# A change to a kernel

A Trainium2 kernel in raw Bass. Each change is traced through the code before it is run; then its result is given, and at the end why.

## The inputs

From the reference program:

~~~python
D_MODEL = 1024
BATCH = 1
SEQ = 512
DEPTH = 1
MEM_LEN = 256
RET_HEADS = 4
RET_HEAD_DIM = 128
RET_WIDTH = RET_HEADS * RET_HEAD_DIM
DIFF_HEADS = 4
DIFF_HALF_DIM = 64
DIFF_V_DIM = 2 * DIFF_HALF_DIM
DIFF_WIDTH = DIFF_HEADS * DIFF_V_DIM
MIX_WIDTH = RET_WIDTH + DIFF_WIDTH
IN_COLS = 4 * RET_WIDTH + 3 * DIFF_WIDTH
MEM_HEADS = 4
MEM_HEAD_DIM = D_MODEL // MEM_HEADS
D_FF = 2816
CHUNK = 128
Q_BLOCK = 128
EPS = 1e-6
NEG_BIG = -1e30
NEG_INF = -1e30
BIG = 1e30
NSA_HEADS = 16
NSA_GROUPS = 4
NSA_HPG = NSA_HEADS // NSA_GROUPS
NSA_DH = 64
NSA_SCALE = NSA_DH ** -0.5
CMP_BLOCK = 32
CMP_STRIDE = 16
CMP_HIDDEN = 128
SEL_BLOCK = 64
SEL_TOPK = 16
N_LOCAL_FORCED = 2
WINDOW = 512
SEL_QBLOCK = 32
WIN_QBLOCK = 128
ML_HEADS = 4
ML_DH = 128
ML_CHUNK = 64
CONV_WIDTH = 4
MEM_DH = 128
MEM_SCALE = MEM_DH ** -0.5
D_FF_2 = -(-8 * D_MODEL // (3 * 256)) * 256
N_BRANCH = 3
NSA_Q = NSA_HEADS * NSA_DH
NSA_KV = NSA_GROUPS * NSA_DH
ML_W = ML_HEADS * ML_DH
def setup_inputs(seed=0):
    out = dict(first_inputs(seed))
    for name, value in second_inputs(seed + 1).items():
        if name != "x":
            out[name + "_2"] = value
    return out
def setup_inputs(seed=0):
    import zlib
    import numpy as np
    out = dict(_drawn_inputs(seed))
    spreads = {}
    factors = {'norm_ffn1': 3.304,
     'ret_norm': 5.545,
     'diff_q_norm': 4.184,
     'diff_k_norm': 4.155,
     'diff_norm': 3.497,
     'norm_mem_q': 8.0,
     'norm_mem_kv': 8.0,
     'mem_q_norm': 8.0,
     'mem_k_norm': 8.0,
     'norm_ffn2': 6.054,
     'cmp_pe_k_2': 64.0,
     'ml_conv_b_2': 28.545,
     'g_mem_2': 5.377,
     'cmp_w1_k_2': 5.018,
     'cmp_w2_k_2': 5.064,
     'cmp_pe_v_2': 8.0,
     'ml_head_g_2': 8.0}
    for name, (base, spread) in spreads.items():
        noise = np.random.default_rng([zlib.crc32(name.encode()), seed]).standard_normal(out[name].shape)
        drawn = base * np.exp(spread * noise) if base else spread * noise
        out[name] = __import__('jax').numpy.asarray(drawn.astype(out[name].dtype))
    for name, factor in factors.items():
        out[name] = (out[name] * factor).astype(out[name].dtype)
    return out
~~~

## The kernel

This version passes the check below. Parts that the changes do not touch are left out, as marked.

~~~python
from contextlib import ExitStack, contextmanager
import numpy as np
import concourse.bass as bass
from concourse import mybir
F32 = mybir.dt.float32
F32R = mybir.dt.float32r
ACT = mybir.ActivationFunctionType
ALU = mybir.AluOpType
AX = mybir.AxisListType
P = 128
D = 1024
T = 512
M = 256
KD = D // P
TT = T // P
# ... lines 16 to 20 left out
HEADS = 4
CMP_L, CMP_S, CMP_N = 32, 16, 31
GATE_COLS = 56
GROUPS = 4
LAM_INIT = 0.2
SLOTS = 6
RING = 4
CHUNKS = (4, 7, 4, 7)
EARLY = ((6, (0, 1)), (4, (2, 3)), (1, ()))
# ... lines 30 to 38 left out
K_ID, K_ONE, K_BLK = 0, 128, 256
K_BASE = 384
K_CAUS = 0
K_CAUST = 512
K_CUM = 1024
K_CADD = 1536
K_CMUL = K_CADD + TT * CMP_N
NTAB = K_CMUL + TT * CMP_N
# ... lines 47 to 60 left out
MIX = dict(products=36, splits=36, highs=36, free0=8, free1=8, free2=7, free3=2, free4=25, free5=25, free6=17, free7=9,
           strips=4, decays=4, scores=48, stats=17, spreads=16, sqs=16, rcp=16, rinv=16, normed=16, negmax=16, exps=32,
           dve=71, probs=16, turned=16, outs=8, gated=3, cats=4, hhis=KD, hlos=KD, plows=3, xs=8, squares=KD, sums=KD - 1,
           cleared=1)
NORM_Q, NORM_K, NORM_D, NORM_R = (0, 3, 7, 11), (1, 5, 9, 13), (2, 6, 10, 14), (4, 8, 12, 15)
LATE = (0, 1, 2, 4, 5, 6)
KV1 = dict(products=16, pieces=2, free0=2, free1=2, free2=2, free3=2, free4=1, free5=1, free6=1, free7=1, sqs=1, rcp=1, rinv=1,
           turned=1, dve=2)
# ... lines 69 to 80 stand in the diff
          free5=2, outs=1, turned=1, free6=1, free7=1, sqs=1, stats=1, free3=1, rcp=1, rinv=1, cats=1)
KV2 = dict(products=8, free0=1, free1=1, free4=1, free5=1)
MEM2 = dict(products=4, splits=4, highs=4, free0=2, free1=2, scores=8, free4=4, free5=4, negmax=8, dve=16, probs=8,
            turned=8, free6=8, outs=4, free7=4)
MERGE = dict(products=6, splits=3, highs=3, free0=3, free1=3, dve=2)
STREAM = [
# ... lines 87 to 93 stand in the diff
def slots_used(panels):
    return panels if panels <= SLOTS else RING
def slot_loads(events):
# ... lines 97 to 102 left out
        self.turn, self.events = None, {}
    def at(self, name, more=0):
        value = self.base.get(name, 0) + more
        if self.turn is not None and self.events.get(name, 0):
            value = self.turn * self.events[name] + value
        return value
    def past(self, events, turns=1):
        for name, k in events.items():
            self.base[name] = self.base.get(name, 0) + k * turns
        for slot, k in slot_loads(events):
            self.base[f"loads{slot}"] = self.base.get(f"loads{slot}", 0) + k * turns
    @contextmanager
    def turns(self, engine, turns, events):
        with engine.Fori(0, turns) as i:
            self.turn = i
            self.events = {**events, **{f"loads{s}": k for s, k in slot_loads(events)}}
            yield i
        self.turn, self.events = None, {}
        self.past(events, turns)
def build(nc, xT, memT, mem2T, par, con, tab, headtab, w8, w7, w4, gatew, cmpw1, cmpw2, outT):
    with ExitStack() as ctx:
        def sb(name, *shape):
            return ctx.enter_context(nc.sbuf_tensor(name, [P, *shape], F32))
        def sbr(name, *shape):
            return ctx.enter_context(nc.sbuf_tensor(name, [P, *shape], F32R))
        def sem(name):
            return ctx.enter_context(nc.semaphore(name))
        bank = [ctx.enter_context(nc.psum_tensor(f"bank{b}", [P, 512], F32)) for b in range(8)]
        x = sb("x", KD, T)
        hhi, hlo = sbr("hhi", KD, T), sbr("hlo", KD, T)
        hid = sb("hid", KF, T)
# ... lines 134 to 137 left out
        slot = [sb(f"slot{s}", KD, P) for s in range(RING)]
        slot += [hid[:, t:t + 2, :].rearrange("p a (b c) -> p (a b) c", c=P) for t in (16, 20)]
        parts = [sbr(f"parts{s}", 2, KD, P) for s in range(2)]
        params = sb("params", NPAR)
        consts = sb("consts", K_BASE)
        tables = sb("tables", NTAB)
        gate_w = sb("gate_w", KD, GATE_COLS)
        w2 = sb("w2", P + 64)
        ssum = sb("ssum", T)
        var = sb("var", T)
        rinv = sb("rinv", T)
        silu = sb("silu", 3, T)
        qs = sb("qs", 2, T)
        ks = sb("ks", 2, T)
        vs = sb("vs", T)
        PT = sb("PT", TT, T)
        sc = sb("sc", 2, T)
        ex = sb("ex", 3, T)
# ... lines 156 to 168 stand in the diff
        w1c = big[:, :].rearrange("p (l h) -> p l h", l=CMP_L)
        sq = sc
        xp = ex[:, :, :].rearrange("p a t -> p (a t)")[:, 0:2 * (T + 3)].rearrange("p (c t) -> p c t", c=2)
# ... lines 172 to 174 left out
        PTc = o_sb[:, 1, :]
        exs = [ex[:, 0, :], ex[:, 1, :], ex[:, 2, :], o_sb[:, 0, :]]
        kvc = hid[:, 8:13, :]
        PTs = (PT, hid[:, 8:12, :])
        scs = (sc[:, 0, :], sc[:, 1, :], hid[:, 12, :], hid[:, 13, :])
        kc_all = hid[:, 15, 0:GROUPS * CMP_N]
# ... lines 181 to 183 left out
        vb_all = hid[:, 16:18, :].rearrange("p a (b c) -> p (a b) c", c=2 * P)
# ... lines 185 to 198 left out
        ident, ones, blocks64 = consts[:, K_ID:K_ID + P], consts[:, K_ONE:K_ONE + P], consts[:, K_BLK:K_BLK + P]
        negmax, esum = lanes[:, 0:2], lanes[:, 4:8]
        negmax4, maxs4, vsum = lanes[:, 0:4], lanes[:, 20:24], lanes[:, 24:40]
        ms, root_ms = hp[:, 0:8], hp[:, 8:16]
        nlam, dn_gain, rsm = lanes[:, 8:9], lanes[:, 9:10], lanes[:, 10:14]
        pebias = lanes[:, 14:16]
        le = lanes[:, 16:18]
        lprod = lanes[:, 18:20]
# ... lines 207 to 213 stand in the diff
        tables_loaded = sem("tables_loaded")
        mem_loaded = sem("mem_loaded")
        cmp_loaded = sem("cmp_loaded")
        loaded = [sem(f"slot{s}_loaded") for s in range(SLOTS)]
        strips = sem("head_strip_loaded")
        twins = sem("key_twins_copied")
        decays = sem("decay_strip_loaded")
        stored = sem("stored")
        free = [sem(f"bank{b}_free") for b in range(8)]
        products = sem("panel_products")
        stats = sem("sums_over_partitions")
        scores = sem("scores_made")
        turned = sem("probs_turned")
        outs = sem("attention_out")
# ... lines 228 to 236 left out
        h32s = sem("h_tiles")
        hlos = sem("h_low_parts")
        xs = sem("x_tiles")
# ... lines 240 to 245 stand in the diff
        dves = sem("vector_steps")
        rinvs = sem("inverse_rms")
        squares = sem("squares")
        sqs = sem("head_squares")
        hhis = sem("h_high_parts")
        exps = sem("exponentials")
        convs = sem("conv_silus")
        acts = sem("scalar_steps")
        sums = sem("square_sums")
        cleared = sem("sum_cleared")
        highs = sem("panel_high_parts")
        splits = sem("panels_split")
        heads = sem("head_tables")
        zeros_set = sem("zeros_set")
        block = ctx.enter_context(nc.Block())
        @block.sync
        def _(sp):
# ... lines 263 to 266 left out
            for phase, (turns, events, ktiles) in enumerate(STREAM):
# ... lines 268 to 283 left out
                if events is KV2 or events is MEM2:
                    for p in range(events["products"]):
# ... lines 286 to 294 left out
                        sp.dma_start(dst, src).then_inc(loaded[p % RING], 16)
                    panel[8] += 12 if events is MEM2 else 0
                    before = RING
                    n.past(events)
                    continue
                if events is MEMA:
                    for p in range(16):
                        sp.wait_ge(products, n.at("products", p + 1 - RING))
                        src = w8[panel[8] + (6 * (p // 2) + 2 + p % 2 if p < 8 else 16 + p)]
                        sp.dma_start(slot[p % RING][:, :, :], src).then_inc(loaded[p % RING], 16)
                    panel[8] += 32
# ... lines 306 to 311 stand in the diff
                        sp.wait_ge(products, n.at("products", p + 1 - RING))
                        dst, i, d = slot[p % RING][:, :, :], (p - 8) // 5, (p - 8) % 5
                        if p < 8:
                            step = 4 if p < 4 else 3
                            first_v = at + 2 + (0 if p < 4 else 16)
                            src = w8[first_v:first_v + 3 * step + 1:step, :, 2 * (p % 4):2 * (p % 4) + 2, :]
                            src = src.rearrange("h p k c -> p h (k c)")
                            dst = dst.rearrange("p (h k) c -> p h (k c)", h=HEADS)
                        elif p < 28:
                            src = w8[at + (16 + 3 * i + d if d < 2 else 4 * i + (0, 1, 3)[d - 2])]
# ... lines 322 to 334 left out
                with n.turns(sp, turns - first, events) as i:
                    for j, k in enumerate(ktiles):
# ... lines 337 to 340 left out
                        sp.dma_start(slot[s][:, 0:k, :], src).then_inc(loaded[s], 16)
                for k in per:
                    panel[k] += per[k] * (turns - first)
                before = c
            n.past(ADD_Z_LAST)
            done = TOTAL["xs"] - KD
            for k in range(KD):
                sp.wait_ge(xs, done + k + 1)
                sp.dma_start(outT[k], x[:, k, :]).then_inc(stored, 16)
            sp.wait_ge(stored, 16 * KD)
# ... lines 351 to 359 stand in the diff
            def add_square(k, parity, width=T):
                pool.wait_ge(squares, n.at("squares", k + 1))
                pool.wait_ge(sums, n.at("sums", k))
                pool.tensor_tensor(ssum[:, 0:width], ssum[:, 0:width], sq[:, parity, 0:width],
                                   ALU.add).then_inc(sums, 1)
# ... lines 365 to 369 left out
            def split(nth, j, product=None, kt=KD, load=1):
                if product != "act":
                    pool.wait_ge(loaded[j], 16 * n.at(f"loads{j}", load))
                    pool.wait_ge(products, n.at("products", product))
                w, (high, low) = slot[j][:, 0:kt, :], (parts[nth % 2][:, c, 0:kt, :] for c in range(2))
                if product != "act":
                    pool.tensor_tensor(high, w, nought.unsqueeze(2).to_broadcast([P, KD, P]), ALU.add).then_inc(highs, 1)
                pool.wait_ge(highs, n.at("highs", nth + 1))
                pool.tensor_tensor(low, w, high.bitcast(F32), ALU.subtract).then_inc(splits, 1)
            def split_turns(turns, events, panels, last=None, between=None):
                with n.turns(pool, turns, events) as i:
                    for nth, j in enumerate(panels):
                        split(nth, j, "act" if last is None else last[nth] if nth < 2 else panels[nth - 2] + 1)
                        if nth == 1 and between is not None:
                            between(i)
# ... lines 385 to 435 left out
            for a in range(3):
                pool.wait_ge(hhis, n.at("hhis", a + 4))
                pool.tensor_tensor(hlo[:, a + 3, :], hid[:, a + 3, :], hhi[:, a + 3, :].bitcast(F32),
                                   ALU.subtract).then_inc(plows, 1)
            clear_sum(0)
            pool.wait_ge(cleared, n.at("cleared", 1))
            for p in range(10, 16):
                split(p, p % RING, "act")
                add_square(p - 10, p % 2)
            add_square(6, 0)
            n.past(MEMA)
            n.past(NORM)
# ... lines 448 to 469 stand in the diff
                split(p, p, p - 1)
            n.past(MEM2)
            split_turns(KD, MERGE, (0, 2, 4))
# ... lines 473 to 477 left out
        def _(pe):
# ... lines 479 to 491 left out
            def h_panel(nth, out, stationary_tokens=False, ready=None, between=None, moving=(hhi, hlo),
                        kt=KD, start=True, stop=True):
                high, low = (parts[nth % 2][:, c, :, :] for c in range(2))
                mhi, mlo = moving
                pe.wait_ge(splits, n.at("splits", nth + 1))
                if stationary_tokens:
                    for t in range(TT):
                        tokens = slice(t * P, (t + 1) * P)
                        if t >= 1 and between is not None:
                            between(t)
                        for k in range(KD):
                            pe.matmul(out(t), mhi[:, k, tokens], high[:, k, :], start=(k == 0), stop=False)
                            pe.matmul(out(t), mhi[:, k, tokens], low[:, k, :], start=False, stop=False)
                            mm = pe.matmul(out(t), mlo[:, k, tokens], high[:, k, :], start=False, stop=(k == KD - 1))
                else:
                    for k in range(kt):
                        if ready is not None:
                            pe.wait_ge(hhis, ready - kt + k + 1)
                        pe.matmul(out, high[:, k, :], mhi[:, k, :], start=(start and k == 0), stop=False)
                        pe.matmul(out, low[:, k, :], mhi[:, k, :], start=False, stop=False)
                    if between is not None:
                        between()
                    for k in range(kt):
                        if ready is not None:
                            pe.wait_ge(hlos, ready - kt + k + 1)
                        mm = pe.matmul(out, high[:, k, :], mlo[:, k, :], start=False, stop=(stop and k == kt - 1))
                mm.then_inc(products, 1)
            def emptied(b, more=0):
                pe.wait_ge(free[b], n.at(f"free{b}", more))
# ... lines 521 to 551 left out
                    tile_columns(k, events.get("free3", 0))
# ... lines 553 to 1020 left out
                tile_columns(k, RESCALE["free3"])
# ... lines 1022 to 1074 left out
            for row, b, done in ((slice(0, 64), 3, stats), (slice(64, P), 6, turned)):
# ... lines 1076 to 1080 left out
                mm.then_inc(done, 1)
            emptied(3, 1)
            pe.matmul(bank[3][:, 0:GROUPS * CMP_N], w2[:, 0:P], hidk, start=True, stop=True).then_inc(stats, 1)
            emptied(6, 1)
            for g in range(GROUPS):
                mm = pe.matmul(bank[6][:, 64 * g:64 * (g + 1)], hidv[:, g, :, :].rearrange("p a b -> p (a b)"),
# ... lines 1087 to 1162 stand in the diff
                scores_of(s, [ident[0:4, s % 4:s % 4 + 1].to_broadcast([4, P])],
                          [rows[0:4, 1 if s < 4 else 3, :]], T)
            n.past(SPREAD)
# ... lines 1166 to 1266 left out
        def _(act):
# ... lines 1268 to 1294 left out
            def copy(out, source, b, scale=1.0):
                act.activation(out, source, ACT.Copy, scale=scale).then_inc(free[b], 1)
# ... lines 1297 to 1623 left out
            act.activation(pebias[:, 0:1], bank[3][:, bias_at:bias_at + 1], ACT.Copy).then_inc(acts, 1)
            act.wait_ge(acts, n.at("acts", 1))
            act.activation(hidk, bank[3][:, 0:all_n], ACT.Silu, bias=pebias[:, 0:1]).then_inc(free[3], 1)
            act.wait_ge(turned, n.at("turned", 1))
            act.activation(pebias[:, 1:2], bank[6][:, bias_at:bias_at + 1], ACT.Copy).then_inc(acts, 1)
            act.wait_ge(acts, n.at("acts", 2))
            act.wait_ge(dves, n.at("dve", 2))
            for a in range(4):
                mm = act.activation(hidv[:, :, a, 0:CMP_N], bank[6][:, 0:all_n].rearrange("p (g b) -> p g b", g=GROUPS),
                                    ACT.Silu, bias=pebias[:, 1:2])
            mm.then_inc(free[6], 1)
# ... lines 1635 to 1687 stand in the diff
                     -1.0 if s < 4 else 1.0)
            n.past(SPREAD)
            act.wait_ge(pads, 1)
            with n.turns(act, HEADS, ML):
# ... lines 1692 to 1694 left out
                for c, dst in ((0, qs), (1, ks)):
                    act.wait_ge(dves, n.at("dve", 4 * c + 4))
                    act.activation(dst[:, 0, :], o_sb[:, c, :], ACT.Silu, bias=hp[:, 8 + c:9 + c]).then_inc(convs, 1)
# ... lines 1698 to 1753 left out
        def _(dve):
# ... lines 1755 to 1843 left out
            def normalise(k, width, gate=None, d_more=0, e_more=0, buffers=(ex[:, 0, :], ex[:, 1, :], ex[:, 2, :])):
                r = rsm[:, k % len(buffers):k % len(buffers) + 1]
                total = esum[:, k % len(buffers):k % len(buffers) + 1]
                dve.wait_ge(exps, n.at("exps", e_more + k + 1))
                dve.reciprocal(r, total).then_inc(dves, 1)
                dve.wait_ge(dves, n.at("dve", d_more + k + 1))
                e = buffers[k % len(buffers)][:, 0:width]
                if gate is None:
                    dve.tensor_scalar(e, e, r, None, ALU.mult).then_inc(probs, 1)
                else:
                    dve.tensor_scalar(e, e, r, gate, ALU.mult, ALU.mult).then_inc(probs, 1)
# ... lines 1855 to 1873 left out
            def step(instruction):
                instruction.then_inc(dves, 1)
                done[0] += 1
                return done[0]
# ... lines 1878 to 2070 left out
            dve.tensor_copy(kvc[:, GROUPS, 0:CMP_L], params[:, C_PE:C_PE + CMP_L]).then_inc(dves, 1)
# ... lines 2072 to 2074 left out
            dve.wait_ge(turned, n.at("turned", 2))
            for a in range(4):
                rows_a, at = slice(32 * a, 32 * a + 32), a // 2 * P + 64 * (a % 2)
                last = dve.tensor_copy(vb_all[rows_a, :, at:at + 64],
# ... lines 2079 to 2141 stand in the diff
            with n.turns(dve, HEADS, ML) as i:
                dve.tensor_scalar(hp[:, 12:16], acol[:, bass.ds(i, 1), :].rearrange("p a t -> p (a t)"), 1.0, None,
                                  ALU.mult)
                dve.tensor_scalar(hp[:, 0:C_HEADN], params[:, bass.ds(C_HEAD + i * C_HEADN, C_HEADN)], 1.0, None,
                                  ALU.mult).then_inc(heads, 1)
                dve.wait_ge(heads, n.at("heads", 1))
# ... lines 2148 to 2218 left out
TOTAL = {"xs": 1 + 2 * KD + 3 * KD}
# ... lines 2220 to 2255 left out
    def cols(start, width=P):
        return slice(start, start + width)
    def two(a, b, width=64):
        return _np.r_[a:a + width, b:b + width]
    w8, w7, w4 = [], [], []
# ... lines 2261 to 2286 left out
    w8.extend(_panels(_np, win, [two(kv(0, g), kv(1, g)) for g in range(GROUPS)]))
# ... lines 2288 to 2343 left out
~~~

## The check

Each version is built for the chip and then run in the instruction-level simulator with its race detector on. The run must end, and the outputs must be finite and agree with the reference within bounds. A version can fail by a data race, a semaphore race, a deadlock, NaN or inf, wrong values, a read of memory that it has not written, or a refusal by the build. The simulator fills memory that was never written with NaN and refuses most reads of bytes that still belong to an earlier tile.

## Change 1, to the kernel above

~~~diff
--- before.py
+++ after.py
@@ -69,12 +69,17 @@
 MEMA = dict(products=16, splits=16, highs=16, free0=4, free1=4, free2=4, free4=4, free5=4, free6=8, free7=4, stats=4,
             spreads=4, sqs=4, rcp=4, rinv=4, normed=4, scores=8, negmax=8, dve=20, probs=8, turned=8, outs=8, hhis=KD,
             hlos=KD, plows=3, xs=8, squares=KD, sums=KD - 1, cleared=1)
-NJ = 32
 CMP = dict(products=4, splits=4, highs=4, free0=2, free1=2, dve=2, acts=2, stats=2, free3=2, turned=2, free6=2)
-NP = NJ // 2
-NSA = dict(products=4, splits=4, highs=4, free0=1, free1=1, free2=1, free3=1 + NP, heads=1, twins=1,
-           scores=8 + NJ, free4=4 + NP, free5=4 + NP, cmps=4, exps=4 + NJ,
-           dve=20 + NJ, probs=4 + NJ, turned=4 + NJ, free6=4 + NP, outs=2, free7=2)
+STEPS = 16 * GROUPS
+QUARTERS = STEPS // 4
+NSA = dict(products=16, splits=16, highs=16, free0=7, free1=7, free2=9, free3=STEPS, free4=STEPS + GROUPS,
+           free5=STEPS + GROUPS, free6=STEPS, free7=5, twins=GROUPS, cscores=2 * GROUPS, cmps=GROUPS, cexps=GROUPS,
+           cprobs=GROUPS, cturned=GROUPS, scores=2 * STEPS, exps=2 * STEPS, probs=2 * STEPS, turned=2 * STEPS, outs=8,
+           dve=5 * GROUPS + STEPS)
+FILL = [(6, 0)] + [(3, 2 + (p < 2)) for p in range(12)] + [(4, 0)]
+V_FILL = [(8, 8)] * 4 + [(12, 0), (0, 0)] + [(5, 4)] * 8
+def earlier(c):
+    return c // 2 if c < 3 else (c + 1) // 2 + (c + 1) % 2
 GATES = dict(outs=1, free7=1, gates=1, acts=5, free2=1, dve=4, stats=2, free3=2, turned=1, free6=1)
 SPREAD = dict(scores=8, free4=4, free5=4)
 ML = dict(products=4, splits=4, highs=4, free0=2, free1=1, free2=1, heads=1, dve=15, convs=2, exps=4, scores=4, free4=2,
@@ -87,7 +92,7 @@
     (KF // 2, FFN_UP, [8] * 4), (1, FFN_DOWN, [k for k in CHUNKS for _ in range(KD)]),
     (1, KV1, [8] * 16), (1, MIX, [8] * 36), (1, MEMA, [8] * 16),
     (KF // 2, FFN_UP, [8] * 4), (1, FFN_DOWN, [k for k in CHUNKS for _ in range(KD)]),
-    (1, KV2, [8] * 8), (1, CMP, [8] * 4), (GROUPS, NSA, [8] * 4), (HEADS, ML, [8] * 4), (1, MEM2, [8] * 4),
+    (1, KV2, [8] * 8), (1, CMP, [8] * 4), (1, NSA, [8] * 16), (HEADS, ML, [8] * 4), (1, MEM2, [8] * 4),
     (KD, MERGE, [8, 8, 8, 4, 8, 4]), (1, OUT_Z, [8] * 8),
     (KF // 2, FFN_UP, [8] * 4), (1, FFN_DOWN, [k for k in CHUNKS for _ in range(KD)]),
 ]
@@ -156,13 +161,9 @@
         lanes = sb("lanes", 64)
         hp = sb("hp", 16)
         gates = sb("gates", TT, 48)
-        ggate = sb("ggate", TT, 12)
         ifp = sb("ifp", TT, 8)
         lf = sb("lf", 4, TT, 4)
         acol = sb("acol", HEADS, TT)
-        kc2 = sb("kc2", CMP_N)
-        vb = sb("vb", 2, P)
-        pc = sb("pc", 4, 32)
         o_sb = sb("o_sb", 2, T)
         big8 = big[:, :].rearrange("p (k t) -> p k t", k=KD)
         stores = [(bigr[:, 0:4, :], bigr[:, 4:8, :]), (hhi, hlo)]
@@ -207,7 +208,12 @@
         maxs = lanes[:, 20:22]
         nought = lanes[:, 53:54]
         least = lanes[:, 56:60]
-        cmx, csum, cgate = lanes[:, 24:28], lanes[:, 28:32], lanes[:, 32:36]
+        cmx, csum = lanes[:, 24:40], hp[:, 0:16]
+        q_of = (qs, big8[:, 4:6, :], qs, big8[:, 4:6, :])
+        k_of = (ks, big8[:, 6:8, :], ks, big8[:, 6:8, :])
+        v_sparse = big8[:, 0:TT, :]
+        c16, e16, pc16 = (t[:, :].rearrange("p (a n) -> p a n", n=32)[:, :, 0:CMP_N] for t in (var, rinv, ssum))
+        kc_of = kc_all.rearrange("p (g b) -> p g b", g=GROUPS)
         x_loaded = sem("x_loaded")
         params_loaded = sem("params_loaded")
         consts_loaded = sem("consts_loaded")
@@ -240,6 +246,10 @@
         negmaxs = sem("negated_maxima")
         probs = sem("probabilities")
         cmps = sem("shifted_compressed_scores")
+        cscores = sem("compressed_scores")
+        cexps = sem("compressed_exponentials")
+        cprobs = sem("compressed_probabilities")
+        cturned = sem("compressed_turned")
         cats = sem("head_outputs")
         mems = sem("memory_normed")
         pads = sem("padding_zeroed")
@@ -306,6 +316,22 @@
                     before = RING
                     n.past(events)
                     continue
+                if events is NSA:
+                    for p in range(16):
+                        sp.wait_ge(products, n.at("products", p + 1 - RING))
+                        dst = slot[p % RING][:, :, :]
+                        if 3 <= p < 7:
+                            first_v = panel[8] + 3
+                            src = w8[first_v:first_v + 13:4, :, 2 * (p - 3):2 * (p - 3) + 2, :].rearrange("h p k c -> p h (k c)")
+                            dst = dst.rearrange("p (h k) c -> p h (k c)", h=GROUPS)
+                        else:
+                            c = p if p < 3 else p - 4
+                            src = w8[panel[8] + 4 * (c // 3) + c % 3]
+                        sp.dma_start(dst, src).then_inc(loaded[p % RING], 16)
+                    panel[8] += 16
+                    before = RING
+                    n.past(events)
+                    continue
                 if events is MIX:
                     at = panel[8]
                     for p in range(36):
@@ -351,9 +377,7 @@
         @block.gpsimd
         def _(pool):
             n = Counts()
-            for z in (pc[:, :, :], nought):
-                last = pool.memset(z, 0.0)
-            last.then_inc(zeros_set, 1)
+            pool.memset(nought, 0.0)
             def clear_sum(stat):
                 pool.wait_ge(stats, n.at("stats", stat))
                 pool.memset(ssum[:, :], 0.0).then_inc(cleared, 1)
@@ -448,22 +472,16 @@
             ffn(True)
             n.past(RESCALE)
             n.past(NORM)
+            pool.wait_ge(stats, n.at("stats"))
+            pool.memset(ssum[:, :], 0.0).then_inc(zeros_set, 1)
             n.past(KV2)
             n.past(GATES)
             for j in range(4):
                 split(j, j, j - 1 if j >= 2 else -KV2["products"])
             n.past(CMP)
-            pool.wait_ge(free[3], n.at("free3"))
-            pool.wait_ge(free[6], n.at("free6"))
-            def group_gates(i):
-                pool.wait_ge(outs, n.at("outs"))
-                pool.wait_ge(probs, n.at("probs"))
-                pool.wait_ge(acts, n.at("acts"))
-                pool.tensor_copy(kc2[:, :], kc_all.rearrange("p (g b) -> p g b", g=GROUPS)[:, bass.ds(i, 1), :].rearrange("p a b -> p (a b)"))
-                pool.tensor_copy(vb[:, :, :].rearrange("p a b -> p (a b)"),
-                                 vb_all[:, bass.ds(i, 1), :].rearrange("p a b -> p (a b)"))
-                pool.tensor_copy(ggate[:, :, :], gates[:, :, bass.ds(i * 12, 12)]).then_inc(heads, 1)
-            split_turns(GROUPS, NSA, range(4), (-1, 0), group_gates)
+            for p in range(16):
+                split(p, p % RING, p - 1, load=1 + p // RING)
+            n.past(NSA)
             n.past(SPREAD)
             split_turns(HEADS, ML, range(4), (0, 0))
             for p in range(HEADS):
@@ -1087,76 +1105,120 @@
                                w2[:, P:P + 64], start=True, stop=True)
             mm.then_inc(turned, 1)
             n.past(CMP)
-            def compressed_scores(i):
+            def sparse_panel(c, a, b):
+                p, out = c if c < 3 else c + 4, bank[c % 2][:, :]
+                high, low = (parts[p % 2][:, part, :, :] for part in range(2))
+                if a == 0:
+                    pe.wait_ge(splits, n.at("splits", p + 1))
+                    emptied(c % 2, earlier(c))
+                for m in range(a, b):
+                    k = m // 2 if m < 16 else m - 16
+                    mm = pe.matmul(out, (low if m < 16 and m % 2 else high)[:, k, :], (hhi if m < 16 else hlo)[:, k, :],
+                                   start=(m == 0), stop=(m == 23))
+                if b == 24:
+                    mm.then_inc(products, 1)
+            def sparse_values(q, a, b):
+                high, low = (parts[(3 + q) % 2][:, part, :, :] for part in range(2))
+                if a == 0:
+                    pe.wait_ge(splits, n.at("splits", 3 + q + 1))
+                for m in range(a, b):
+                    t, j = (m // 4, m // 2 % 2) if m < 16 else ((m - 16) // 2, m % 2)
+                    at = (0, 1, 2, 7)[t]
+                    if q == 0 and m < 16 and m % 4 == 0:
+                        emptied(at, (2, 1, 0, 0)[t])
+                    out = bank[at][:, :].rearrange("p (h c) -> p h c", h=GROUPS)
+                    mm = pe.matmul(out, (hhi if m < 16 else hlo)[:, 2 * q + j, t * P:(t + 1) * P],
+                                   (low if m < 16 and m % 2 else high)[:, j::2, :],
+                                   start=(q == 0 and m < 16 and m % 4 == 0), stop=(q == 3 and m >= 16 and j == 1))
+                if b == 24:
+                    mm.then_inc(products, 1)
+            def woven(first, count, piece):
+                while count:
+                    p, a = divmod(first, 24)
+                    b = min(24, a + count)
+                    piece(p, a, b)
+                    first, count = first + b - a, count - (b - a)
+            def compressed_scores(g):
+                for odd in range(2):
+                    emptied((3 * g + odd) % 2, earlier(3 * g + odd) + 1)
+                    emptied(4 + odd, 17 * g)
+                emptied(3, 16 * g)
+                for t in range(TT):
+                    for pair in range(2):
+                        for odd in range(2):
+                            half, at = slice(64 * odd, 64 * odd + 64), (2 * t + pair) * 32
+                            mm = pe.matmul(bank[4 + odd][:, at:at + CMP_N], q_of[g][half, pair, t * P:(t + 1) * P],
+                                           kc_of[half, g, :], start=True, stop=True)
+                            if t == TT - 1 and pair == 1:
+                                mm.then_inc(cscores, 1)
+            def turn_compressed(g):
+                pe.wait_ge(cprobs, n.at("cprobs", g + 1))
+                emptied(2, 1 + 2 * g)
+                for t in range(TT):
+                    mm = pe.transpose(bank[2][:, t * P:(t + 1) * P], ssum[:, t * P:(t + 1) * P], ident)
+                mm.then_inc(cturned, 1)
+            def sparse_scores(s):
+                g, pair, br, row = s // 16, s // 8 % 2, s // 4 % 2, s % 4
+                if s % 16 == 0:
+                    pe.wait_ge(twins, 32 * n.at("twins", g + 1))
                 for odd in range(2):
                     half = slice(64 * odd, 64 * odd + 64)
-                    emptied(4 + odd, i)
-                    for p in range(2):
-                        mm = pe.matmul(bank[4 + odd][:, p * 32:p * 32 + CMP_N], qs[half, p, i * P:(i + 1) * P],
-                                       kc2[half, :], start=True, stop=True)
-                    mm.then_inc(scores, 1)
-            def turn_compressed(i):
-                pe.wait_ge(probs, n.at("probs", i + 1))
-                emptied(6, i)
-                pe.transpose(bank[6][:, 0:P], pc[:, :, :].rearrange("p a b -> p (a b)"), ident).then_inc(turned, 1)
-            def first_compressed():
-                emptied(0, 1)
-                emptied(1, 1)
-                pe.wait_ge(heads, n.at("heads", 1))
-                compressed_scores(0)
-            def next_compressed(t):
-                turn_compressed(t - 1)
-                if t + 1 < TT:
-                    compressed_scores(t + 1)
-            with n.turns(pe, GROUPS, NSA):
-                emptied(0)
-                h_panel(0, bank[0][:, :])
-                emptied(1)
-                h_panel(1, bank[1][:, :])
-                emptied(3)
-                h_panel(2, bank[3][:, :], between=first_compressed)
-                compressed_scores(1)
-                emptied(2)
-                h_panel(3, lambda t: bank[2][:, t * P:(t + 1) * P], True, between=next_compressed)
-                emptied(3, 1)
-                pe.wait_ge(twins, 32 * n.at("twins", 1))
-                for p in range(NP + 3):
-                    if p == 1:
-                        turn_compressed(TT - 1)
-                    if p < NP:
-                        pair, br, i = p // 8, p // 4 % 2, p % 4
-                        emptied(4, 4 + p)
-                        emptied(5, 4 + p)
-                        for odd in range(2):
-                            half = slice(64 * odd, 64 * odd + 64)
-                            pe.matmul(bank[4 + odd][:, 0:(i + 1) * P], qs[half, pair, i * P:(i + 1) * P],
-                                      ks[half, br, 0:(i + 1) * P], start=True, stop=True).then_inc(scores, 1)
-                    if p >= 3 and (p - 3) % 4 == 3:
-                        pair, br = (p - 3) // 8, (p - 3) // 4 % 2
-                        emptied(6, 4 + p - 2)
-                        emptied(3, 1 + p - 2)
-                        if br == 0:
-                            emptied(2, 1)
-                            emptied(7, pair)
-                            pe.matmul(bank[7][:, :], vb[:, pair, :], PTc, start=True, stop=True)
-                        for j in range(TT):
-                            for odd in range(2):
-                                mm = pe.matmul(bank[7][64 * odd:64 * odd + 64, j * P:T],
-                                               vs[:, j * P + 64 * br:j * P + 64 * br + 64], PTs[odd][:, j, j * P:T],
-                                               start=False, stop=False, skip_group_check=True)
-                        if br == 1:
-                            mm.then_inc(outs, 1)
-                    if 2 <= p < NP + 2:
-                        a, i = p - 2, (p - 2) % 4
-                        pe.wait_ge(probs, n.at("probs", 4 + 2 * a + 2))
-                        emptied(6, 4 + a)
-                        emptied(3, 1 + a)
-                        for odd in range(2):
-                            source = exs[(2 * a + odd) % 4]
-                            for b in range(i + 1):
-                                mm = pe.transpose(bank[(6, 3)[odd]][:, b * P:(b + 1) * P],
-                                                  source[:, b * P:(b + 1) * P], ident)
-                            mm.then_inc(turned, 1)
+                    emptied(4 + odd, 17 * g + 1 + s % 16)
+                    pe.matmul(bank[4 + odd][:, 0:(row + 1) * P], q_of[g][half, pair, row * P:(row + 1) * P],
+                              k_of[g][half, br, 0:(row + 1) * P], start=True, stop=True).then_inc(scores, 1)
+            def turn_sparse(s):
+                pe.wait_ge(probs, n.at("probs", 2 * s + 2))
+                for odd in range(2):
+                    emptied((6, 3)[odd], s)
+                    for b in range(s % 4 + 1):
+                        mm = pe.transpose(bank[(6, 3)[odd]][:, b * P:(b + 1) * P],
+                                          exs[(2 * s + odd) % 4][:, b * P:(b + 1) * P], ident)
+                    mm.then_inc(turned, 1)
+            def sparse_out(c):
+                g, pair, br = c // 4, c // 2 % 2, c % 2
+                out = bank[(7, 2)[pair]]
+                emptied(6, 4 * c + 4)
+                emptied(3, 4 * c + 4)
+                if br == 0:
+                    for b in range(2):
+                        emptied(b, (3, 2)[b])
+                    emptied(2, 2 + 2 * g)
+                    emptied(7, 1 + g)
+                    pe.matmul(out[:, :], vb_all[:, g, pair * P:(pair + 1) * P], PTc, start=True, stop=True)
+                for j in range(TT):
+                    for odd in range(2):
+                        mm = pe.matmul(out[64 * odd:64 * odd + 64, j * P:T],
+                                       v_sparse[:, j, g * P + 64 * br:g * P + 64 * br + 64], PTs[odd][:, j, j * P:T],
+                                       start=False, stop=False, skip_group_check=True)
+                if br == 1:
+                    mm.then_inc(outs, 1)
+            for c in range(3):
+                sparse_panel(c, 0, 24)
+            compressed_scores(0)
+            woven(0, 20, sparse_values)
+            panels_done, values_done = 3 * 24, 20
+            for s in range(STEPS + 3):
+                g, p = s // 16, s % 16
+                fill = V_FILL[p] if g == 0 and p < len(V_FILL) else FILL[p] if 0 < g < GROUPS - 1 and p < len(FILL) else (0, 0)
+                if s < STEPS:
+                    if p == 0 and g >= 1:
+                        compressed_scores(g)
+                    sparse_scores(s)
+                for nth in range(2):
+                    if s < 5:
+                        woven(values_done, fill[nth], sparse_values)
+                        values_done += fill[nth]
+                    else:
+                        woven(panels_done, fill[nth], sparse_panel)
+                        panels_done += fill[nth]
+                    if nth == 0:
+                        if s >= 6 and s % 4 == 2:
+                            sparse_out((s - 6) // 4)
+                        if 2 <= s < STEPS + 2:
+                            turn_sparse(s - 2)
+                if p == 4 and s < STEPS:
+                    turn_compressed(g)
+            n.past(NSA)
             pe.wait_ge(dves, n.at("dve"))
             pe.wait_ge(acts, n.at("acts"))
             for s in range(8):
@@ -1635,53 +1697,60 @@
             act.wait_ge(stats, n.at("stats", 2))
             copy(kc_all, bank[3][:, 0:all_n], 3)
             n.past(CMP)
-            act.wait_ge(zeros_set, 1)
-            with n.turns(act, GROUPS, NSA) as i:
-                act.wait_ge(products, n.at("products", 1))
-                copy(qs[:, 0, :], bank[0][:, :], 0, 64 ** -0.5)
-                act.wait_ge(products, n.at("products", 2))
-                copy(qs[:, 1, :], bank[1][:, :], 1, 64 ** -0.5)
-                def compressed_exp(s):
-                    act.wait_ge(cmps, n.at("cmps", s + 1))
-                    c4 = sc[:, s % 2, 0:P].rearrange("p (a b) -> p a b", a=4)[:, :, 0:CMP_N]
-                    e4 = ex[:, s % 2, 0:P].rearrange("p (a b) -> p a b", a=4)[:, :, 0:CMP_N]
-                    act.activation(e4, c4, ACT.Exp).then_inc(exps, 1)
-                def place_compressed(s):
-                    act.wait_ge(turned, n.at("turned", s + 1))
-                    copy(PTc[:, s * P:(s + 1) * P], bank[6][:, 0:P], 6)
-                compressed_exp(0)
-                act.wait_ge(products, n.at("products", 3))
-                act.activation(ks[0:64, 0, :], bank[3][0:64, :], ACT.Copy, scale=-1.0)
-                copy(ks[64:P, 1, :], bank[3][64:P, :], 3, -1.0)
-                act.wait_ge(free[3], n.at("free3", 1))
-                act.dma_start(ks[64:P, 0, :], ks[0:64, 0, :]).then_inc(twins, 16)
-                act.dma_start(ks[0:64, 1, :], ks[64:P, 1, :]).then_inc(twins, 16)
-                for s in range(1, TT):
-                    compressed_exp(s)
-                    place_compressed(s - 1)
-                act.wait_ge(products, n.at("products", 4))
-                copy(vs[:, :], bank[2][:, :], 2)
-                for p in range(NP + 2):
-                    if p >= 2:
-                        for odd in range(2):
-                            k, row, b = 2 * (p - 2) + odd, (p - 2) % 4, (6, 3)[odd]
-                            act.wait_ge(turned, n.at("turned", 4 + k + 1))
-                            copy(PTs[odd][:, 0:row + 1, row * P:(row + 1) * P],
-                                 bank[b][:, 0:(row + 1) * P].rearrange("p (a b) -> p a b", a=row + 1), b)
-                    if p < NP:
-                        for k in (2 * p, 2 * p + 1):
-                            b, width = 4 + k % 2, (p % 4 + 1) * P
-                            act.wait_ge(free[b], n.at(f"free{b}", 4 + p + 1))
-                            act.activation(exs[k % 4][:, 0:width], scs[k % 4][:, 0:width], ACT.Exp,
-                                           bias=least[:, k % 4:k % 4 + 1], scale=-1.0,
-                                           accum_out=esum[:, k % 4:k % 4 + 1]).then_inc(exps, 1)
-                    if p == 0:
-                        place_compressed(TT - 1)
-                    if p == 11:
-                        act.wait_ge(outs, n.at("outs", 1))
-                        copy(hid[:, bass.ds(i * 2, 1), :].rearrange("p a t -> p (a t)"), bank[7][:, :], 7)
-                act.wait_ge(outs, n.at("outs", 2))
-                copy(hid[:, bass.ds(i * 2 + 1, 1), :].rearrange("p a t -> p (a t)"), bank[7][:, :], 7)
+            def query_or_key(c):
+                g, p = c // 3, c if c < 3 else c + 4
+                act.wait_ge(products, n.at("products", p + 1))
+                if c % 3 < 2:
+                    copy(q_of[g][:, c % 3, :], bank[c % 2][:, :], c % 2, 64 ** -0.5)
+                    return
+                k, b = k_of[g], c % 2
+                act.activation(k[0:64, 0, :], bank[b][0:64, :], ACT.Copy, scale=-1.0)
+                copy(k[64:P, 1, :], bank[b][64:P, :], b, -1.0)
+                act.wait_ge(free[b], n.at(f"free{b}", earlier(c) + 1))
+                act.dma_start(k[64:P, 0, :], k[0:64, 0, :]).then_inc(twins, 16)
+                act.dma_start(k[0:64, 1, :], k[64:P, 1, :]).then_inc(twins, 16)
+            def place_sparse(s):
+                row = s % 4
+                for odd in range(2):
+                    act.wait_ge(turned, n.at("turned", 2 * s + odd + 1))
+                    b = (6, 3)[odd]
+                    copy(PTs[odd][:, 0:row + 1, row * P:(row + 1) * P],
+                         bank[b][:, 0:(row + 1) * P].rearrange("p (a b) -> p a b", a=row + 1), b)
+            def sparse_exponentials(s):
+                for odd in range(2):
+                    b, k, width = 4 + odd, (2 * s + odd) % 4, (s % 4 + 1) * P
+                    act.wait_ge(free[b], n.at(f"free{b}", s // 16 * 17 + 1 + s % 16 + 1))
+                    act.activation(exs[k][:, 0:width], scs[k][:, 0:width], ACT.Exp, bias=least[:, k:k + 1], scale=-1.0,
+                                   accum_out=esum[:, k:k + 1]).then_inc(exps, 1)
+            for c in range(3):
+                query_or_key(c)
+            panels_made = 3 * 24
+            for s in range(STEPS + 3):
+                g, p = s // 16, s % 16
+                if s == 5:
+                    act.wait_ge(products, n.at("products", 7))
+                    for t, b in enumerate((0, 1, 2, 7)):
+                        copy(v_sparse[:, t, :], bank[b][:, :], b)
+                if p == 5 and s < STEPS:
+                    act.wait_ge(cturned, n.at("cturned", g + 1))
+                    copy(PTc, bank[2][:, :], 2)
+                if 2 <= s < STEPS + 2:
+                    place_sparse(s - 2)
+                if s < STEPS:
+                    sparse_exponentials(s)
+                if s < STEPS and p == 0:
+                    act.wait_ge(cmps, n.at("cmps", g + 1))
+                    act.activation(e16, c16, ACT.Exp).then_inc(cexps, 1)
+                if s >= 10 and s % 8 == 3 or s == STEPS + 2:
+                    c = (s - 8) // 8
+                    act.wait_ge(outs, n.at("outs", c + 1))
+                    copy(hid[:, c, :], bank[(7, 2)[c % 2]][:, :], (7, 2)[c % 2])
+                fill = V_FILL[p] if g == 0 and p < len(V_FILL) else FILL[p] if 0 < g < GROUPS - 1 and p < len(FILL) else (0, 0)
+                if s >= 5:
+                    for c in range(panels_made // 24, (panels_made + sum(fill)) // 24):
+                        query_or_key(c)
+                    panels_made += sum(fill)
+            n.past(NSA)
             for s in range(8):
                 act.wait_ge(scores, n.at("scores", s + 1))
                 copy((negM if s < 4 else emb)[:, s % 4, :], bank[4 + s % 2][:, :], 4 + s % 2,
@@ -2079,63 +2148,64 @@
                                        bank[6][rows_a, 0:GROUPS * 64].rearrange("p (g b) -> p g b", g=GROUPS))
             last.then_inc(free[6], 1)
             n.past(CMP)
-            with n.turns(dve, GROUPS, NSA):
-                dve.wait_ge(heads, n.at("heads", 1))
-                done = [0]
-                def step(instruction):
-                    instruction.then_inc(dves, 1)
-                    done[0] += 1
-                    return done[0]
-                def front(s):
-                    c4 = sc[:, s % 2, 0:P].rearrange("p (a b) -> p a b", a=4)[:, :, 0:CMP_N]
-                    add = tables[:, K_CADD + s * CMP_N:K_CADD + (s + 1) * CMP_N]
-                    for odd in range(2):
-                        dve.wait_ge(scores, n.at("scores", 2 * s + odd + 1))
-                        dve.tensor_tensor(c4[:, odd::2, :],
-                                          bank[4 + odd][:, 0:64].rearrange("p (a b) -> p a b", a=2)[:, :, 0:CMP_N],
-                                          add.unsqueeze(1).to_broadcast([P, 2, CMP_N]),
-                                          ALU.add).then_inc(free[4 + odd], 1)
-                    dve.wait_ge(free[5], n.at("free5", s + 1))
-                    step(dve.tensor_reduce(cmx, c4, AX.X, ALU.max))
-                    dve.wait_ge(dves, n.at("dve", done[0]))
-                    dve.tensor_tensor(c4, c4, cmx.unsqueeze(2).to_broadcast([P, 4, CMP_N]),
-                                      ALU.subtract).then_inc(cmps, 1)
-                def back(s):
-                    e4 = ex[:, s % 2, 0:P].rearrange("p (a b) -> p a b", a=4)[:, :, 0:CMP_N]
-                    mul = tables[:, K_CMUL + s * CMP_N:K_CMUL + (s + 1) * CMP_N]
-                    dve.wait_ge(exps, n.at("exps", s + 1))
-                    step(dve.tensor_reduce(csum, e4, AX.X, ALU.add))
-                    dve.wait_ge(dves, n.at("dve", done[0]))
-                    step(dve.reciprocal(cgate, csum))
-                    dve.wait_ge(dves, n.at("dve", done[0]))
-                    step(dve.tensor_tensor(cgate, cgate, ggate[:, s, 0::3], ALU.mult))
-                    step(dve.tensor_tensor(e4, e4, mul.unsqueeze(1).to_broadcast([P, 4, CMP_N]), ALU.mult))
-                    dve.wait_ge(dves, n.at("dve", done[0]))
-                    if s >= 1:
-                        dve.wait_ge(turned, n.at("turned", s))
-                    dve.tensor_tensor(pc[:, :, 0:CMP_N], e4, cgate.unsqueeze(2).to_broadcast([P, 4, CMP_N]),
+            done[0] = 0
+            def compressed_front(g):
+                c4 = var[:, :].rearrange("p (t a n) -> p t a n", t=TT, a=4)
+                add = tables[:, K_CADD:K_CADD + TT * CMP_N].rearrange("p (t n) -> p t n", t=TT)
+                for odd in range(2):
+                    dve.wait_ge(cscores, n.at("cscores", 2 * g + odd + 1))
+                    dve.tensor_tensor(c4[:, :, odd::2, 0:CMP_N],
+                                      bank[4 + odd][:, 0:256].rearrange("p (t a n) -> p t a n", t=TT, a=2)[:, :, :, 0:CMP_N],
+                                      add.unsqueeze(2).to_broadcast([P, TT, 2, CMP_N]), ALU.add).then_inc(free[4 + odd], 1)
+                for odd in range(2):
+                    dve.wait_ge(free[4 + odd], n.at(f"free{4 + odd}", 17 * g + 1))
+                s = step(dve.tensor_reduce(cmx, c16, AX.X, ALU.max))
+                dve.wait_ge(dves, n.at("dve", s))
+                dve.tensor_tensor(c16, c16, cmx.unsqueeze(2).to_broadcast([P, 16, CMP_N]), ALU.subtract).then_inc(cmps, 1)
+            def compressed_back(g):
+                mul = tables[:, K_CMUL:K_CMUL + TT * CMP_N].rearrange("p (t n) -> p t n", t=TT)
+                e4 = rinv[:, :].rearrange("p (t a n) -> p t a n", t=TT, a=4)[:, :, :, 0:CMP_N]
+                dve.wait_ge(cexps, n.at("cexps", g + 1))
+                s = step(dve.tensor_reduce(csum, e16, AX.X, ALU.add))
+                dve.wait_ge(dves, n.at("dve", s))
+                step(dve.tensor_tensor(e4, e4, mul.unsqueeze(2).to_broadcast([P, TT, 4, CMP_N]), ALU.mult))
+                s = step(dve.reciprocal(csum, csum))
+                dve.wait_ge(dves, n.at("dve", s))
+                s = step(dve.tensor_tensor(csum.rearrange("p (t a) -> p t a", t=TT), csum.rearrange("p (t a) -> p t a", t=TT),
+                                           gates[:, :, 12 * g:12 * g + 12:3], ALU.mult))
+                dve.wait_ge(dves, n.at("dve", s))
+                if g >= 1:
+                    dve.wait_ge(cturned, n.at("cturned", g))
+                dve.tensor_tensor(pc16, e16, csum.unsqueeze(2).to_broadcast([P, 16, CMP_N]), ALU.mult).then_inc(cprobs, 1)
+            def sparse_minima(s):
+                width = (s % 4 + 1) * P
+                for odd in range(2):
+                    b, k = 4 + odd, (2 * s + odd) % 4
+                    dve.wait_ge(scores, n.at("scores", 2 * s + odd + 1))
+                    dve.tensor_tensor_reduce(scs[k][:, 0:width], bank[b][:, 0:width],
+                                             tables[:, K_CAUS + T - width:K_CAUS + T], 1.0, 3e38,
+                                             ALU.add, ALU.min, least[:, k:k + 1]).then_inc(free[b], 1)
+            def sparse_probs(s):
+                g, pair, br, row, a = s // 16, s // 8 % 2, s // 4 % 2, s % 4, 2 * s % 4
+                dve.wait_ge(exps, n.at("exps", 2 * s + 2))
+                made = step(dve.reciprocal(rsm[:, a:a + 2], esum[:, a:a + 2]))
+                dve.wait_ge(dves, n.at("dve", made))
+                for odd in range(2):
+                    e, gate = exs[a + odd][:, 0:(row + 1) * P], 12 * g + 3 * (2 * pair + odd) + 1 + br
+                    dve.tensor_scalar(e, e, rsm[:, a + odd:a + odd + 1], gates[:, row, gate:gate + 1], ALU.mult,
                                       ALU.mult).then_inc(probs, 1)
-                front(0)
-                for s in range(1, TT):
-                    dve.wait_ge(cmps, n.at("cmps", s))
-                    front(s)
-                    back(s - 1)
-                back(TT - 1)
-                for p in range(NP + 1):
-                    if p < NP:
-                        width = (p % 4 + 1) * P
-                        for k in (2 * p, 2 * p + 1):
-                            b = 4 + k % 2
-                            dve.wait_ge(scores, n.at("scores", 8 + k + 1))
-                            dve.memset(lanes[:, 44 + k % 4:45 + k % 4], 0.0)
-                            dve.tensor_tensor_reduce(scs[k % 4][:, 0:width], bank[b][:, 0:width],
-                                                     tables[:, K_CAUS + T - width:K_CAUS + T], 1.0, 3e38,
-                                                     ALU.add, ALU.min, least[:, k % 4:k % 4 + 1]).then_inc(free[b], 1)
-                    if p >= 1:
-                        pair, br, row = (p - 1) // 8, (p - 1) // 4 % 2, (p - 1) % 4
-                        for odd in range(2):
-                            gate = (2 * pair + odd) * 3 + 1 + br
-                            normalise(2 * (p - 1) + odd, (row + 1) * P, ggate[:, row, gate:gate + 1], 20, 4, exs)
+            dve.wait_ge(zeros_set, 1)
+            for s in range(STEPS + 1):
+                if s < STEPS and s % 16 == 0:
+                    compressed_front(s // 16)
+                if s < STEPS:
+                    sparse_minima(s)
+                if s >= 1:
+                    sparse_probs(s - 1)
+                if s % 16 == 1:
+                    compressed_back(s // 16)
+            assert done[0] == NSA["dve"], done
+            n.past(NSA)
             n.past(SPREAD)
             dve.wait_ge(turned, n.at("turned"))
             dve.memset(xp[:, :, 0:3], 0.0).then_inc(pads, 1)
~~~

### Trace

1. The hunks in order.
- The constants give `NSA` one pass of 64 steps and 16 panels, with new `FILL`, `V_FILL` and `earlier`.
- `STREAM` runs `NSA` once.
- `ggate`, `kc2`, `vb` and `pc` go. `cmx`, `csum`, `q_of`, `k_of`, `v_sparse`, `c16`, `e16` and `pc16` are views of lanes, `hp`, `qs`, `ks`, `big8`, `var`, `rinv` and `ssum`.
- Four semaphores `cscores`, `cexps`, `cprobs`, `cturned` are new.
- SP loads 16 panels into slots 0 to 3.
- Pool clears `ssum` and splits 16 panels.
- PE gets a woven schedule over banks 0 to 7.
- ACT gets the matching copies and exponentials.
- DVE gets compressed softmax, minima and probabilities.

2. Event totals. Panels c=0..11 alternate banks 0 and 1, six each, and values add one each: 7 and 7. Bank 2 has one value copy, four `PTc` copies and four outputs: 9. Bank 7 has 1+4=5. Banks 4 and 5 have 64+4. Banks 3 and 6 have one copy per `place_sparse`: 64. DVE steps are 1+4 per group plus 64, which equals `5 * GROUPS + STEPS`. All constants agree.

3. `earlier(c)` by hand: 0, 0, 1, 2, 3, 3, 4 for c=0..6. Bank 1 before c=3 has been freed by c=1 and by the values: 2. Bank 0 before c=4 has c=0, c=2 and values: 3. Correct.

4. Does the weave finish panels in `products` order? Values: 20 up front, then 4·16=64 at s=0..3 and 12 at s=4, which is 96 = 4·24. Panels of group 1: eight entries of 9 make 72. `FILL` sums 6+2·6+10·5+4=72. So `products` reaches 7 at s=4, and panels p=7 onward follow. Pool's `split(p, p % RING, p - 1, ...)` waits until panel p-2 is consumed, so `parts[p % 2]` is free. SP waits for `p + 1 - RING` products before reusing a slot. This holds.

5. First trips, group 0. `compressed_scores(0)` waits free0 at 1 and free1 at 1, met by the two query copies, then free4 and free5 at 0 and free3 at 0. Here `more` is 0 and the base count covers the copy of `kc_all` out of bank 3 in `CMP`. It runs. `turn_compressed(0)` at s=4 waits `cprobs` 1 and free2 1. ACT's value copies at s=5 need `products` 7, issued by PE earlier in s=4, and `place_sparse(2)`, whose `turn_sparse(2)` comes before `turn_compressed` in s=4. `cprobs` 1 comes from DVE's `compressed_back(0)` at its s=1, fed by `cexps` 1 from ACT's s=0. No cycle.

6. Is a buffer overwritten too early in steps 0 to 15? `sparse_exponentials(s)` writes `exs[(2*s+odd)%4]` after `place_sparse(s - 2)` waited `turned` for step s-2, so the transposes that read it are complete. `scs` is rewritten by `sparse_minima(s)` after `sparse_probs(s - 2)` waited on `exps` of s-2. `PTs` is rewritten by `place_sparse(4c+4)`, after `turned` of step 4c+4, and PE issues `sparse_out(c)` before that transpose; the Trainium skill's TensorE page says matmuls complete in program order. `sparse_out(c)` waits free6 and free3 at 4c+4 while turns up to step 4c+3 have been issued: exactly 4c+4. Fine.

7. New storage. `ssum` is cleared by Pool after `stats`, and DVE waits `zeros_set` before writing `pc16`, so the padding column of each 32 is written. `v_sparse` is written by ACT after `products` 7, behind PE's `CMP` use of `big`. `csum` steps are each separated by a wait on `dves`. The 4-D access patterns stay at partition plus three dims. No early fault appears on the printed lines.

8. Middle trip, the group change. At s=16 PE meets `if p == 0 and g >= 1: compressed_scores(g)`. Its waits for g=1: `earlier(3)+1` = 3 on bank 1 and 4 on bank 0, provided by panels 3 and 4, woven during s=5..13. Banks 4 and 5 at 17: one compressed front plus sixteen minima for s=0..15, whose scores are all issued. These can be met.

9. The remaining wait is `emptied(3, 16 * g)`, that is free3 at base+16. Which increments can supply it? Query and key copies free `c % 2`; value copies free 0, 1, 2, 7; `PTc` and pair-1 outputs free 2. Only `place_sparse` with odd=1 frees bank 3, once per step, and it waits `turned` at `2*s+odd+1`.

10. How many turns has PE issued by then? The loop calls `turn_sparse(s - 2)` under `if 2 <= s < STEPS + 2`, after the scores. At s=15 it calls `turn_sparse(13)`. Turns 0..13 exist: 14 in number. `turn_sparse(14)` stands later in the body of s=16, and `turn_sparse(15)` in s=17, both behind the blocked wait on the same queue. So free3 reaches base+14 at most.

11. Could the count be read otherwise? `n.at` outside `turns` returns base plus `more`, and no `turns` is open here. `n.past(NSA)` is applied only after the loop. The same counting makes step 6 exact, so base is consistent. No other engine raises bank 3's semaphore during this phase. ACT, after step 15's exponentials, stops at s=16 in `place_sparse(14)` waiting for `turned`, which PE has not issued. DVE stops for `cscores` of group 1. Every engine is held behind PE.

12. The later groups, g=2 and g=3, would ask 32 and 48 with 30 and 46 available, the same shortfall of two. The storage and count checks closed, and nothing in group 0 fails before this point. The stop is certain on every schedule, so the forecast is a hang on PE at s=16 in the wait for bank 3.

Verdict before the run: it deadlocks (chance of passing: 3 in 100).

### Result

The version deadlocked.

~~~text
DeadlockException: Deadlock detected!
simulate(): machine quiescent with 56 timeline(s) still parked — deadlock:
  core 0 I-10627: parked on SemWait { wait: SyncWait { sync_type: semaphore, id: 127, ant_name: Some("probs_turned"), wait_mode: sem_ge_imm, wait_value: Some(57), wait_reg: None }, receive_overhead_ns: 8 }
  core 0 I-12948: parked on SemWait { wait: SyncWait { sync_type: semaphore, id: 144, ant_name: Some("compressed_scores"), wait_mode: sem_ge_imm, wait_value: Some(3), wait_reg: None }, receive_overhead_ns: 7 }
[cut]
~~~

## Trying a fix

Steps 8 to 11 found this. `compressed_scores` 3 is `2 * g + odd + 1` at g=1, while `probs_turned` 57 fits ACT's wait in `place_sparse(14)`, likely base 28 plus 29. The repair keeps only the base wait on bank 3, which orders the `kc_all` copy before its reads.

~~~diff
--- before.py
+++ after.py
@@ -1143,5 +1143,5 @@
                     emptied((3 * g + odd) % 2, earlier(3 * g + odd) + 1)
                     emptied(4 + odd, 17 * g)
-                emptied(3, 16 * g)
+                emptied(3)
                 for t in range(TT):
                     for pair in range(2):
~~~

With `more` at 0 the wait asks for what step 5 showed the first group meets, so PE reaches `turn_sparse(14)` at s=16. `compressed_scores` writes banks 4 and 5 only, so bank 3 needs no further guard there, and `turn_sparse` keeps its own waits on it. Later ACT increments are ordered after the counted ones. The risk is a fault in groups 1 to 3, or in the left-out lines behind them, that the hang hid; the counts for banks 2, 4, 5 and 7 close by hand. Chance of passing: 90 in 100.

The patched version passed the check.

The run confirms that the base wait on bank 3 suffices and that groups 1 to 3 and the later phases, left-out lines included, run to the end with correct values; the patched version was not run on a chip. The patch cures the fault and gives up no overlap, since in groups 1 to 3 PE has already passed the same count. The base of 28, called likely, is the sum of the printed `turned` counts.

## Why change 1 failed

The deciding rule comes from the code: a queue runs in program order, so a wait cannot be met by increments that depend on instructions behind it on the same queue. Before the change, `emptied(3)` and `emptied(3, 1)` asked only for copies of panels, transposes or other products that PE had already issued. The Trainium skill's page on hangs names unsatisfiable semaphore waits as a cause, so a chip would hang too (not run).

The trace in hindsight. The forecast was right, and step 10 decided it. One detail of step 8 is false: `V_FILL[5]` is `(0, 0)`, so nothing is woven at s=5, and the panels of group 1 are woven during s=6..13, not s=5..13. They are still complete before s=16, so that step's conclusion stands. The printed messages show ACT waiting for the first transposes of step 14 and DVE waiting for the compressed scores of group 1. PE's own wait is not among the printed lines, but the patched run, which changes only that wait, bears out that PE stopped at the group change. Steps 5 and 7 relied partly on left-out lines of `CMP` and earlier phases; the patched version, which differs only in this wait, bears them out under the simulator.

To carry over. When a per-turn loop is flattened into a software pipeline whose later stages lag behind the first, recount every wait at a group boundary against the increments that the same queue has already made possible before it, not against the group's full total.
